# A change to a kernel

A Trainium2 kernel in Tile. Each change is traced through the code before it is run; then its result is given, and at the end why.

## The inputs

From the reference program:

~~~python
D_MODEL = 1024
BATCH = 1
SEQ = 1024
DEPTH = 1
DEC_BATCH = 8
DEC_SEQ = 8
PAST_LEN = 1024
PAGE_SIZE = 128
N_META = 16
ATTN_HEADS = 4
HEAD_DIM = 64
V_DIM = 2 * HEAD_DIM
ATTN_WIDTH = ATTN_HEADS * V_DIM
CONV_WIDTH = D_MODEL - ATTN_WIDTH
QK_COLS = ATTN_HEADS * 2 * HEAD_DIM
IN_COLS = 2 * QK_COLS + ATTN_WIDTH + 3 * CONV_WIDTH
CONV_K = 3
D_FF = 2816
Q_BLOCK = 128
RMS_EPS = 1e-6
SUBLN_EPS = 1e-5
NEG_INF = -1e30
kernel_name = "hymba_diffattn_shortconv_macaron_step"
_drawn_inputs = setup_inputs
def setup_inputs(seed: int = 0) -> dict:
    key = jax.random.key(seed)
    ks = jax.random.split(key, 32)
    n_pages = PAST_LEN // PAGE_SIZE
    n_used = DEC_BATCH * n_pages
    n_pool = n_used + n_used // 4
    f32 = jnp.float32
    def nrm(k, shape, scale):
        return jax.random.normal(k, shape, f32) * scale
    def gain(k):
        return 1.0 + nrm(k, (DEPTH, D_MODEL), 0.05)
    page_table = jax.random.permutation(ks[0], n_pool)[:n_used].reshape(DEC_BATCH, n_pages).astype(jnp.int32)
    return {
        "x_prompt": nrm(ks[1], (BATCH, SEQ, D_MODEL), 1.0),
        "x_sample": nrm(ks[2], (DEC_BATCH, DEC_SEQ, D_MODEL), 1.0),
        "cache_k": nrm(ks[3], (DEPTH, n_pool, PAGE_SIZE, ATTN_HEADS, 2, HEAD_DIM), 1.0),
        "cache_v": nrm(ks[4], (DEPTH, n_pool, PAGE_SIZE, ATTN_HEADS, V_DIM), 1.0),
        "state_conv": nrm(ks[5], (DEPTH, DEC_BATCH, CONV_K - 1, CONV_WIDTH), 1.0),
        "page_table": page_table,
        "meta_tokens": nrm(ks[6], (N_META, D_MODEL), 1.0),
        "ffn1_pre_g": gain(ks[7]),
        "ffn1_w_gate": nrm(ks[8], (DEPTH, D_MODEL, D_FF), D_MODEL ** -0.5),
        "ffn1_w_up": nrm(ks[9], (DEPTH, D_MODEL, D_FF), D_MODEL ** -0.5),
        "ffn1_w_down": nrm(ks[10], (DEPTH, D_FF, D_MODEL), D_FF ** -0.5),
        "ffn1_post_g": gain(ks[11]),
        "mix_pre_g": gain(ks[12]),
        "w_in": nrm(ks[13], (DEPTH, D_MODEL, IN_COLS), D_MODEL ** -0.5),
        "lambda_q1": nrm(ks[14], (DEPTH, HEAD_DIM), 0.1),
        "lambda_k1": nrm(ks[15], (DEPTH, HEAD_DIM), 0.1),
        "lambda_q2": nrm(ks[16], (DEPTH, HEAD_DIM), 0.1),
        "lambda_k2": nrm(ks[17], (DEPTH, HEAD_DIM), 0.1),
        "subln_g": 1.0 + nrm(ks[18], (DEPTH, V_DIM), 0.05),
        "conv_w": nrm(ks[19], (DEPTH, CONV_K, CONV_WIDTH), CONV_K ** -0.5),
        "w_out": nrm(ks[20], (DEPTH, D_MODEL, D_MODEL), D_MODEL ** -0.5),
        "mix_post_g": gain(ks[21]),
        "ffn2_pre_g": gain(ks[22]),
        "ffn2_w_gate": nrm(ks[23], (DEPTH, D_MODEL, D_FF), D_MODEL ** -0.5),
        "ffn2_w_up": nrm(ks[24], (DEPTH, D_MODEL, D_FF), D_MODEL ** -0.5),
        "ffn2_w_down": nrm(ks[25], (DEPTH, D_FF, D_MODEL), D_FF ** -0.5),
        "ffn2_post_g": gain(ks[26]),
    }
def setup_inputs(seed=0):
    import zlib
    import numpy as np
    out = dict(_drawn_inputs(seed))
    spreads = {}
    factors = {'lambda_q1': 8.0, 'subln_g': 2.692, 'ffn2_post_g': 3.556}
    for name, (base, spread) in spreads.items():
        noise = np.random.default_rng([zlib.crc32(name.encode()), seed]).standard_normal(out[name].shape)
        drawn = base * np.exp(spread * noise) if base else spread * noise
        out[name] = __import__('jax').numpy.asarray(drawn.astype(out[name].dtype))
    for name, factor in factors.items():
        out[name] = (out[name] * factor).astype(out[name].dtype)
    return out
~~~

## The kernel

This version passes the check below. Parts that the changes do not touch are left out, as marked.

~~~python
import math
from contextlib import ExitStack, contextmanager, nullcontext
import concourse.bass as bass
import concourse.tile as tile
from concourse import mybir
from concourse._compat import with_exitstack
F32 = mybir.dt.float32
F32R = mybir.dt.float32r
I32 = mybir.dt.int32
AF = mybir.ActivationFunctionType
ALU = mybir.AluOpType
AX = mybir.AxisListType
P = 128
D = 1024
C = D // P
N_META, SEQ = 16, 1024
TP = N_META + SEQ
DB, DT = 8, 8
TS = DB * DT
T = TP + TS
TG = [(0, 384), (384, 768), (768, 1104)]
H, DH, DV = 4, 64, 128
FF = 2816
NF = FF // P
BLOCKS = [2] * 11
PAGE, NPG = 128, 8
LAMBDA_INIT = 0.8 - 0.6 * math.exp(-0.0)
RMS_EPS, SUBLN_EPS = 1e-6, 1e-5
BW = 1104
K_ID, K_OND, K_ONV, K_MASK, K_MNEW, K_E, K_SEL, K_SGN = 0, 128, 256, 384, 896, 1536, 1568, 1600
K_W = 1602
@with_exitstack
def hybrid_step(ctx: ExitStack, tc: tile.TileContext, ins, outs, n_pool):
    nc = tc.nc
    pool = lambda name, bufs, space=None: ctx.enter_context(
        tc.tile_pool(name=name, bufs=bufs, **({"space": space} if space else {})))
    const = pool("const", 1)
    tmp = pool("tmp", 3)
    small = pool("small", 3)
    yp = pool("yp", 1)
    hs = pool("hs", 5)
    rawp = pool("raw", 2)
    dram = pool("dram", 1, bass.MemoryType.DRAM)
    def enter_pool(name, space=bass.MemoryType.SB):
        guard = tc.tile_pool(name=name, bufs=1, space=space, reuse_waits="tile")
        return guard, guard.__enter__()
    def enter_psum(name, **banks):
        guard, p = enter_pool(name, bass.MemoryType.PSUM)
        return guard, (p, banks)
    def leave(*guards):
        for g in guards:
            g.__exit__(None, None, None)
    MIX_BANKS = {"qk": 3, "fl": 2, "po": 2, "op": 1}
    MIX = {"qk": 9, "p": 6, "at": 5, "w": 4}
    FFN_BANKS = {"mm": 4, "dn": 3, "st": 1}
    ps_guard, psum = enter_psum("ps_in", **FFN_BANKS)
    act_guard, act = enter_pool("act_in")
    w_guard, wp = enter_pool("w_in")
    sync = nc.sync
    uid = [0]
    def nm(s):
        uid[0] += 1
        return f"{s}_{uid[0]}"
    def work(dt=F32):
        return hs.tile([P, BW], dt, tag="hs", name=nm("w"))
    def raw_tile(n=1024):
        return rawp.tile([P, BW], F32, tag="raw", name=nm("raw"))[:, :n]
    W_BUFS = [10]
    def w_tile():
        return wp.tile([P, 1024], F32R, tag="w", name=nm("w"), bufs=W_BUFS[0])
    def bank(tag):
        p, banks = psum
        return p.tile([P, 512], F32, tag=tag, name=nm(tag), bufs=banks[tag])
    cst = const.tile([P, K_W], F32, name="cst")
    sync.dma_start(cst, ins["consts"])
    ident = cst[:, K_ID:K_ID + P]
    onesD = cst[:, K_OND:K_OND + P]
    onesV = cst[:, K_ONV:K_ONV + P]
    gains = const.tile([P, 6, C], F32, name="gains")
    sync.dma_start(gains, ins["gains"])
    misc = const.tile([P, 13], F32, name="misc")
    sync.dma_start(misc, ins["misc"])
    lamv = tmp.tile([P, 4, DH], F32, tag="q", name="lamv", bufs=1)
    sync.dma_start(lamv, ins["lams"].to_broadcast([P, 4, DH]))
    pt = const.tile([1, DB * NPG], I32, name="pt")
    sync.dma_start(pt, ins["page_table"])
# ... lines 87 to 89 left out
    one = const.tile([1, 1], F32, name="one")
    nc.vector.memset(one, 1.0)
    sub_g = const.tile([P, 1], F32, name="sub_g")
    nc.vector.tensor_scalar(sub_g, misc[:, 12:13], 1.0 - LAMBDA_INIT, None, op0=ALU.mult)
    eps_r = const.tile([P, 1], F32, name="eps_r")
    nc.vector.memset(eps_r, RMS_EPS)
    eps_s = const.tile([P, 1], F32, name="eps_s")
    nc.vector.memset(eps_s, SUBLN_EPS)
    lt = tmp.tile([P, 2, DH], F32, tag="r", name="lt", bufs=2)
    nc.vector.tensor_tensor(lt, lamv[:, 0::2, :], lamv[:, 1::2, :], op=ALU.mult)
    ls = const.tile([P, 2], F32, name="ls")
    nc.vector.tensor_reduce(ls, lt, op=ALU.add, axis=AX.X)
    nc.scalar.activation(ls, ls, AF.Exp)
    lr = const.tile([P, 2], F32, name="lr")
    nc.vector.memset(lr[:, 0:1], 1.0)
    nc.vector.scalar_tensor_tensor(lr[:, 1:2], ls[:, 1:2], -LAMBDA_INIT, ls[:, 0:1],
                                   op0=ALU.add, op1=ALU.subtract)
    sgn = const.tile([P, 1], F32, name="sgn")
    nc.vector.scalar_tensor_tensor(sgn, cst[:, K_SGN + 1:K_SGN + 2], lr[:, 1:2],
                                   cst[:, K_SGN:K_SGN + 1], op0=ALU.mult, op1=ALU.add)
    x_spill = [dram.tile([P, C, b - a], F32, name=f"x_spill{i}") for i, (a, b) in enumerate(TG)]
    x_mid = [dram.tile([P, C, b - a], F32, name=f"x_mid{i}") for i, (a, b) in enumerate(TG)]
    qk_spill = dram.tile([8, P, 2, TP], F32, name="qk_spill")
    v_spill = dram.tile([H, P, 2, 9, DV], F32, name="v_spill")
    part_spill = [dram.tile([P, C, b - a], F32, name=f"part_spill{i}") for i, (a, b) in enumerate(TG)]
    oc_spill = dram.tile([8, P, T], F32, name="oc_spill")
    def split_unit(src, low_on):
        hi, lo = w_tile(), w_tile()
        raw = raw_tile()
        sync.dma_start(raw, src)
        nc.scalar.activation(hi, raw, AF.Copy)
        low_on.tensor_tensor(lo, raw, hi.bitcast(F32), op=ALU.subtract)
        return hi, lo
    last_pe = [None]
    def three(ps, lh, ll, rh, rl, first, last):
        nc.tensor.matmul(ps, lh, rh, start=first, stop=False)
        nc.tensor.matmul(ps, lh, rl, start=False, stop=False)
        last_pe[0] = nc.tensor.matmul(ps, ll, rh, start=False, stop=last).ins
    def in_turn(f, *args):
        with tc.issue_after(last_pe[0]):
            return f(*args)
    TMP = {"q": 1, "r": 2, "sq": 2, "ss": 3, "xr": 4}
    def temp(tag, n):
        return tmp.tile([P, 384], F32, tag=tag, name=nm(tag), bufs=TMP[tag])[:, :n]
    def rsqrt(r, ss_ps, n, eps_t, eps, load=True, on=nc.vector):
        q = temp("q", n)
        if load:
            tc.keep_in_program_order(nc.scalar.preload_act_table_set("natural_log_exp_and_others"))
        nc.scalar.activation(q, ss_ps, AF.Ln, bias=eps_t)
        nc.scalar.activation(r, q, AF.Exp, scale=-0.5)
        nc.scalar.activation(q, r, AF.Square)
        nc.vector.scalar_tensor_tensor(q, ss_ps, eps, q, op0=ALU.add, op1=ALU.mult)
        on.tensor_scalar(q, q, -0.5, 1.5, op0=ALU.mult, op1=ALU.add)
        on.tensor_tensor(r, r, q, op=ALU.mult)
        return r
    def sq_add(ss, src, first, n, on):
        if first:
            nc.scalar.activation(ss, src, AF.Square)
        else:
            s = temp("sq", n)
            nc.scalar.activation(s, src, AF.Square)
            on.tensor_tensor(ss, ss, s, op=ALU.add)
    def mean_r(r, ss, n):
        ps = bank("st")[:, :n]
        nc.tensor.matmul(ps, onesD, ss, start=True, stop=True)
        return rsqrt(r, ps, n, eps_r, RMS_EPS)
    def norm_r(i, ss):
        n = TG[i][1] - TG[i][0]
        return mean_r(const.tile([P, n], F32, tag=f"R{i}", name=nm("R"), bufs=1), ss, n)
    def act_tiles(i):
        n = TG[i][1] - TG[i][0]
        return (act.tile([P, C, n], F32R, tag=f"ah{i}", name=nm("ah")),
                act.tile([P, C, n], F32R, tag=f"al{i}", name=nm("al")))
    def y_tile(i):
        return yp.tile([P, C, TG[i][1] - TG[i][0]], F32, tag=f"y{i}", name=nm("y"))
    def split_gain(ah, al, x, c, g):
        gc = gains[:, g, c:c + 1]
        nc.scalar.activation(ah[:, c, :], x, AF.Copy, scale=gc)
        nc.vector.scalar_tensor_tensor(al[:, c, :], x, gc, ah[:, c, :].bitcast(F32), op0=ALU.mult, op1=ALU.subtract)
    AD = [1, 1, 0, 1, 1, 0, 1, 0]
    SQ = [1,0]*4
    def junction(i, y, ss, res, g_post, g_pre, dst):
        n = TG[i][1] - TG[i][0]
        xr = act.tile([P, C, n], F32, tag=f"ah{i}", name=nm("xr"), bufs=1)
        sync.dma_start(xr, res)
        r = mean_r(temp("r", n), ss, n)
        if g_pre is not None:
            ss2 = temp("ss", n)
            ah, al = act_tiles(i)
        for c in range(C):
            x = y[:, c, :]
            nc.vector.scalar_tensor_tensor(x, x, gains[:, g_post, c:c + 1], r, op0=ALU.mult, op1=ALU.mult)
            (nc.gpsimd if g_pre is not None or AD[c] else nc.vector).tensor_tensor(x, x, xr[:, c, :], op=ALU.add)
            if g_pre is not None:
                split_gain(ah, al, x, c, g_pre)
                sq_add(ss2, x, c == 0, n, nc.gpsimd if SQ[c] else nc.vector)
            elif c % 2:
                sync.dma_start(dst[:, c - 1:c + 1, :], y[:, c - 1:c + 1, :])
        if g_pre is None:
            yield None
        else:
            sync.dma_start(dst, y)
            yield ah, al
            yield norm_r(i, ss2)
    class Inputs:
        def __init__(self):
            self.of = [None] * 3
        def __getitem__(self, i):
            return self.of[i]
        def halves(self, i, gen):
            self.of[i] = next(gen)
        def rms(self, i, gen):
            self.of[i] += (next(gen),)
    def products(i, ws):
        ps = [bank("mm")[:, :TG[i][1] - TG[i][0]] for _ in ws]
        for c in range(C):
            s = slice(c * P, (c + 1) * P)
            for p_, w in zip(ps, ws):
                three(p_, w[0][:, s], w[1][:, s], a[i][0][:, c, :], a[i][1][:, c, :], c == 0, c == C - 1)
        return ps
    def meet(gens, run, n, tail):
# ... lines 211 to 224 left out
        for u in range(n):
            in_turn(run, 2, [u])
    def ffn(gens, pre, tail, w_gu, w_dn, g_post, g_pre, res, dst, fetch):
        ys = [y_tile(i) for i in range(3)]
        f0 = 0
        for b, nb in enumerate(BLOCKS):
# ... lines 231 to 234 left out
            hid = {}
            def gate(i, f, pg):
                t0, t1 = TG[i]
                g = sg[f][:, t0:t1]
                nc.vector.tensor_tensor(g, pg, a[i][2], op=ALU.mult)
                nc.scalar.activation(g, g, AF.Silu)
                nc.gpsimd.tensor_tensor(g, g, a[i][2], op=ALU.mult)
            def half(i, f, x):
                if (f, i) in hid:
                    n = TG[i][1] - TG[i][0]
                    return hid[f, i][:, x * n:(x + 1) * n]
                return hid[f][x][:, TG[i][0]:TG[i][1]]
            def up(i, f, pu):
                v = sg[f][:, TG[i][0]:TG[i][1]]
                hh, hl = half(i, f, 0), half(i, f, 1)
                nc.vector.tensor_tensor(v, v, pu, op=ALU.mult)
                nc.scalar.activation(hh, v, AF.Copy)
                nc.vector.tensor_tensor(hl, v, hh.bitcast(F32), op=ALU.subtract)
            def down(i, d):
                t0, t1 = TG[i]
                ps = bank("dn")[:, :t1 - t0]
                s = slice(d * P, (d + 1) * P)
                for f in fs:
                    three(ps, wd[f][0][:, s], wd[f][1][:, s], half(i, f, 0), half(i, f, 1), f == fs[0], f == fs[-1])
                if b == 0:
                    nc.scalar.activation(ys[i][:, d, :], ps, AF.Copy)
                else:
                    nc.vector.tensor_tensor(ys[i][:, d, :], ys[i][:, d, :], ps, op=ALU.add)
            def w_down(f):
                wd[f] = split_unit(w_dn[f * P:(f + 1) * P, :], nc.vector)
            if not last:
                todo = [(f, x) for f in fs for x in range(2)]
                if b == 0:
# ... lines 268 to 270 left out
                    pre.append(split_unit(w_gu[1, 0], nc.gpsimd))
                    def run(i, us):
                        for u, ps in zip(us, products(i, [pre[u] for u in us])):
                            f, x = head[u]
                            (gate, up)[x](i, f, ps)
# ... lines 276 to 302 left out
            def ups(i, f):
                hid[f, i] = work(F32R)
                up(i, f, products(i, [gu[f]])[0])
            def downs(i):
                n = TG[i][1] - TG[i][0]
                ss = temp("ss", n)
                for d in range(C):
                    down(i, d)
                    sq_add(ss, ys[i][:, d, :], d == 0, n, (nc.vector, nc.gpsimd)[d % 2])
                gens.append(junction(i, ys[i], ss, res[i], g_post, g_pre, dst[i]))
            def ended(i):
                if fetch:
                    nxt.halves(i, gens[i])
                else:
                    next(gens[i])
# ... lines 318 to 335 left out
    def enter(i):
        n = TG[i][1] - TG[i][0]
        x = y_tile(i)
        ah, al = act_tiles(i)
        ss = temp("ss", n)
        for c in range(C):
            sync.dma_start(x[:, c, :], ins[f"x{i}"][:, c, :])
            split_gain(ah, al, x[:, c, :], c, G_F1PRE)
            sq_add(ss, x[:, c, :], c == 0, n, nc.gpsimd)
        yield ah, al
        yield norm_r(i, ss)
# ... lines 347 to 353 left out
    w_in = ins["w_in"]
    extra = yp.tile([P, 2112], F32, tag="y2", name="extra")
    qs = extra[:, 0:1024].rearrange("p (h b q) -> p h b q", h=H, b=DB)
    ks = extra[:, 1024:1344].rearrange("p (h k) -> p h k", h=H)
    o_s = extra[:, 1344:1600].rearrange("p (h b q) -> p h b q", h=H, b=DB)
    v_new = extra[:80, 1600:2112]
    nc.gpsimd.memset(extra[:, 0:1024], 0.0)
    def proj(u):
        w = split_unit(w_in[u], nc.gpsimd)
        return lambda i: products(i, [w])[0]
    def prompt_part(i):
        return TG[i][0], min(TG[i][1], TP)
    def qk_part(i, x, ps):
        nc.vector.tensor_tensor(x[:, TG[i][0]:TG[i][1]], ps, a[i][2], op=ALU.mult)
    def store(u, x):
        h = u % 4
        if u < 8:
            hl = yp.tile([P, 2, TP], F32R, tag=f"y{u % 2}", name=nm("hl"))
# ... lines 372 to 374 left out
        if u < 4:
            for m in range(2):
                r = slice(m * DH, (m + 1) * DH)
                nc.vector.tensor_copy(qs[r, h, :, m * 8:m * 8 + 8], x[r, TP:T].rearrange("p (b q) -> p b q", b=DB))
        elif u < 8:
            nc.vector.tensor_copy(ks[:, h, :], x[:, T - 80:T])
            sync.dma_start(outs["k_t"][h], x[:, :T])
        else:
            sync.dma_start(outs["v_t"][h], x[:, :T])
            hl = yp.tile([P, 2, 9, DV], F32R, tag=f"y{u % 2}", name=nm("hl"))
            for j0, j1, n, rows in ((0, 4, P, P), (4, 8, P, P), (8, 9, 80, N_META)):
                ps = bank("dn")
                for j in range(j0, j1):
                    nc.tensor.transpose(ps[:n, (j - j0) * P:(j - j0 + 1) * P], x[:, j * P:j * P + n], ident)
                hi, lo = hl[:rows, 0, j0:j1, :], hl[:rows, 1, j0:j1, :]
                src = ps[:rows, :(j1 - j0) * P].rearrange("p (j e) -> p j e", j=j1 - j0)
                nc.scalar.activation(hi, src, AF.Copy)
                nc.vector.tensor_tensor(lo, src, hi.bitcast(F32), op=ALU.subtract)
            nc.scalar.activation(v_new[:, h * DV:(h + 1) * DV], ps[:80, :P], AF.Copy)
            sync.dma_start(v_spill[h, :, :, 0:8, :], hl[:, :, 0:8, :].bitcast(F32))
            sync.dma_start(v_spill[h, :N_META, :, 8, :], hl[:N_META, :, 8, :].bitcast(F32))
    def load_qk(h, new, got=(), n=6):
        got = list(got)
        for x in range(len(got), n):
            u, parts = ((h, (0, 1)), (4 + h, (0, 0)), (4 + h, (1, 1)))[x % 3]
            r = slice(x // 3 * DH, (x // 3 + 1) * DH)
            t = new()
            for half, part_ in enumerate(parts):
                sync.dma_start(t[half * DH:(half + 1) * DH, :].bitcast(F32), qk_spill[u, r, part_, :])
            got.append(t)
        return got
    def load_v(h):
        t = act.tile([P, 2, 9, DV], F32R, tag="vs", name=nm("vs"), bufs=2)
        sync.dma_start(t[:, :, 0:8, :].bitcast(F32), v_spill[h, :, :, 0:8, :])
        sync.dma_start(t[:N_META, :, 8, :].bitcast(F32), v_spill[h, :N_META, :, 8, :])
        return t[:, 0], t[:, 1]
    def conv_chunk(j):
        u = wp.tile([P, TP + 2], F32, tag="u", name=nm("u"), bufs=1)
        us = tmp.tile([P, DB, 10], F32, tag="us", name=nm("us"), bufs=1)
        nc.gpsimd.memset(u[:, 0:2], 0.0)
        sync.dma_start(us[:, :, 0:2], ins["state"][j])
        taps = [misc[:, j * 3 + t:j * 3 + t + 1] for t in range(3)]
        width = lambda i: TG[i][1] - TG[i][0]
        gate = [temp("xr", width(i)) for i in range(3)]
        for unit, x in ((16 + j, 0), (20 + j, 1)):
            get = proj(unit)
            for i in range(3):
                ps, g = get(i), gate[i]
                if x == 0:
                    nc.scalar.activation(g, ps, AF.Copy)
                    nc.gpsimd.tensor_tensor(g, g, a[i][2], op=ALU.mult)
                else:
                    nc.vector.tensor_tensor(g, g, ps, op=ALU.mult)
        get = proj(12 + j)
        for i in range(3):
            T0, T1 = TG[i]
            t0, t1 = prompt_part(i)
            n = t1 - t0
            R, g = a[i][2], gate[i]
            nc.gpsimd.tensor_tensor(u[:, 2 + t0:2 + t1], g[:, :n], R[:, :n], op=ALU.mult)
            y = temp("ss", T1 - T0)
            nc.vector.tensor_scalar(y[:, :n], u[:, t0:t1], taps[0], None, op0=ALU.mult)
            for t in (1, 2):
                nc.vector.scalar_tensor_tensor(y[:, :n], u[:, t0 + t:t1 + t], taps[t], y[:, :n], op0=ALU.mult, op1=ALU.add)
            if i == 2:
                v3 = lambda ap: ap.rearrange("p (b q) -> p b q", b=DB)
                nc.vector.tensor_tensor(us[:, :, 2:10], v3(g[:, n:n + TS]), v3(R[:, n:n + TS]), op=ALU.mult)
                yy = v3(y[:, n:n + TS])
                nc.vector.tensor_scalar(yy, us[:, :, 0:8], taps[0], None, op0=ALU.mult)
                for t in (1, 2):
                    nc.vector.scalar_tensor_tensor(yy, us[:, :, t:t + 8], taps[t], yy, op0=ALU.mult, op1=ALU.add)
            nc.gpsimd.tensor_tensor(y, y, R, op=ALU.mult)
            co = temp("xr", T1 - T0)
            nc.vector.tensor_tensor(co, y, get(i), op=ALU.mult)
            sync.dma_start(oc_spill[4 + j][:, T0:T1], co)
        sync.dma_start(outs["conv_p"][j], u[:, TP:TP + 2])
        sync.dma_start(outs["conv_s"][j], us[:, :, 8:10])
    def sub_norm(po, n, dst):
        sq = temp("sq", n)
        nc.scalar.activation(sq, po, AF.Square)
        ps = bank("po")[:, :n]
        nc.tensor.matmul(ps, onesV, sq, start=True, stop=True)
        r = rsqrt(temp("r", n), ps, n, eps_s, SUBLN_EPS, load=False, on=nc.gpsimd)
        o = temp("xr", n)
        nc.vector.scalar_tensor_tensor(o, po, sub_g, r, op0=ALU.mult, op1=ALU.mult)
        sync.dma_start(dst, o)
    def prompt_jobs(h, qk):
        pairs = {}
        def scores(qi):
            (q1, kh, kl), _ = [qk[h][0][x::3] for x in range(3)], None
            rows = N_META if qi == 0 else P
            q0 = 0 if qi == 0 else N_META + (qi - 1) * P
            nk = N_META + qi * P
            npc = -(-nk // 512)
            cuts = [(nk * x // npc) // 16 * 16 for x in range(npc)] + [nk]
            p = [act.tile([P, TP], F32, tag="p", name=nm("p"), bufs=MIX["p"]) for _ in range(2)]
            mx = small.tile([P, 2, 4], F32, tag="mx", name=nm("mx"), bufs=4)
            for m in range(2):
                for x in range(npc):
                    k0, k1 = cuts[x], cuts[x + 1]
                    ps = bank("qk")[:rows, :k1 - k0]
                    lt = q1[m][:, q0:q0 + rows]
                    nc.tensor.matmul(ps, lt, kh[m][:, k0:k1], start=True, stop=False)
                    last_pe[0] = nc.tensor.matmul(ps, lt, kl[m][:, k0:k1], start=False, stop=True).ins
                    if x == npc - 1:
                        if qi == 0:
                            mk = cst[:rows, K_MASK + 384:K_MASK + 384 + rows]
                        else:
                            mk = cst[:rows, K_MASK + 512 - (k1 - k0):K_MASK + 512]
                    else:
                        mk = cst[:rows, K_MASK:K_MASK + 1].to_broadcast([rows, k1 - k0])
                    nc.vector.tensor_tensor_reduce(p[m][:rows, k0:k1], ps, mk, scale=DH ** -0.5, scalar=-3e38,
                                                   op0=ALU.add, op1=ALU.max, accum_out=mx[:rows, m, x:x + 1])
            return rows, nk, npc, p, mx
        def weights(got):
            rows, nk, npc, p, mx = got
            nm_ = small.tile([P, 2], F32, tag="nm", name=nm("nm"))
            nc.vector.tensor_reduce(nm_[:rows], mx[:rows, :, :npc], op=ALU.max, axis=AX.X, negate=True)
            sm = small.tile([P, 2], F32, tag="sm", name=nm("sm"))
            for m in (1, 0):
                nc.scalar.activation(p[m][:rows, :nk], p[m][:rows, :nk], AF.Exp, bias=nm_[:rows, m:m + 1],
                                     accum_out=sm[:rows, m:m + 1])
            nc.vector.reciprocal(sm[:rows], sm[:rows])
            nc.vector.tensor_tensor(sm[:rows], sm[:rows], lr[:rows], op=ALU.mult)
            nc.gpsimd.tensor_scalar(p[1][:rows, :nk], p[1][:rows, :nk], sm[:rows, 1:2], 1.0, op0=ALU.mult, op1=ALU.mult)
            nc.vector.scalar_tensor_tensor(p[0][:rows, :nk], p[0][:rows, :nk], sm[:rows, 0:1], p[1][:rows, :nk],
                                           op0=ALU.mult, op1=ALU.add)
            return p[0]
        def halves(pr):
            qa, qb = 2 * pr + 1, 2 * pr + 2
            lead = N_META if pr == 0 else 0
            new = lambda: act.tile([P, 1088], F32R, tag="at", name=nm("at"), bufs=MIX["at"])
# ... lines 507 to 518 left out
        def flip(aw, qi):
            pr = max(qi - 1, 0) // 2
            rows = N_META if qi == 0 else P
            if qi == 0 or (qi % 2 and pr):
                halves(pr)
            tiles = pairs[pr]
            off = 0 if qi == 0 else (N_META if pr == 0 else 0) + (qi - 1) % 2 * P
            def out(ps, j0, n, kr):
                for j in range(j0, j0 + n, 2):
                    m = min(2, j0 + n - j)
                    src = ps[:kr, (j - j0) * P:(j - j0 + m) * P].rearrange("p (j q) -> p j q", q=P)[:, :, :rows]
                    t = tiles[j // 2]
                    dh, dl = t[:kr, 0:m, off:off + rows], t[:kr, 2:2 + m, off:off + rows]
                    nc.scalar.activation(dh, src, AF.Copy)
                    nc.vector.tensor_tensor(dl, src, dh.bitcast(F32), op=ALU.subtract)
            for j0 in range(0, qi, 4):
                js = range(j0, min(j0 + 4, qi))
                ps = bank("fl")
                for j in js:
                    nc.tensor.transpose(ps[:, (j - j0) * P:(j - j0) * P + rows], aw[:rows, j * P:(j + 1) * P],
                                        ident[:rows, :rows])
                out(ps, j0, len(js), P)
            ps = bank("fl")
            nc.tensor.transpose(ps[:N_META, :rows], aw[:rows, qi * P:qi * P + N_META], ident[:rows, :rows])
            t = tiles[qi // 2]
            dh, dl = t[:N_META, qi % 2, off:off + rows], t[:N_META, 2 + qi % 2, off:off + rows]
            nc.scalar.activation(dh, ps[:N_META, :rows], AF.Copy)
            nc.vector.tensor_tensor(dl, ps[:N_META, :rows], dh.bitcast(F32), op=ALU.subtract)
            if qi and qi % 2 == 0:
                w = 272 if pr == 0 else 256
                po = bank("po")[:, :w]
                for j in range(qi + 1):
                    t, jj = tiles[j // 2], j % 2
                    kr = N_META if j == qi else P
                    vh, vl = qk[h][1]
                    three(po, vh[:kr, j, :], vl[:kr, j, :], t[:kr, jj, :w], t[:kr, 2 + jj, :w],
                          j == 0, j == qi)
                c0 = 0 if pr == 0 else N_META + pr * 256
                sub_norm(po, w, oc_spill[h][:, c0:c0 + w])
        return [(lambda _, qi=qi: scores(qi), weights, lambda aw, qi=qi: flip(aw, qi)) for qi in range(9)]
    places, paged = {}, []
    def page(pg, cache, tag):
        if tag not in places:
            t = yp.tile([P, 6, 512], F32, tag={"kp": "y0", "vp": "y1"}[tag], name=nm(tag))
            places[tag] = [t[:, n, :] for n in range(6)] + [None] * 3
        t = places[tag].pop(0)
        places[tag].append(t)
        if t is None:
            t = wp.tile([P, 512], F32, tag=tag, name=nm(tag), bufs=3)
        paged.append(sync.dma_start(t, cache[bass.ds(pg, 1)].rearrange("o p f -> (o p) f")).ins)
        return t
    def sample_jobs(b):
        vt_ = []
        def scores(_):
            p = wp.tile([P, BW], F32, tag="p", name=nm("p"), bufs=2)
            with tc.issue_after(paged[-2 * NPG - 1]) if b > 1 else nullcontext():
                pgs = [sync.value_load(pt[0:1, b * NPG + g:b * NPG + g + 1], min_val=0, max_val=n_pool - 1)
                       for g in range(NPG)]
            kt = [page(pg, ins["cache_k"], "kp") for pg in pgs]
            mx = small.tile([P, 2, 4], F32, tag="mx", name=nm("mx"), bufs=4)
            for x in range(3):
                ps = bank("sa")
                n = 512 if x < 2 else 80
                if x < 2:
                    for g in range(4):
                        for h in range(H):
                            nc.tensor.matmul(ps[32 * h:32 * h + 32, g * P:(g + 1) * P], qs[:, h, b, :],
                                             kt[4 * x + g][:, h * P:(h + 1) * P],
                                             start=True, stop=True, tile_position=(0, 32 * h))
                    mk = cst[:, K_MASK:K_MASK + 1].to_broadcast([P, n])
                else:
                    for h in range(H):
                        nc.tensor.matmul(ps[32 * h:32 * h + 32, :80], qs[:, h, b, :], ks[:, h, :],
                                         start=True, stop=True, tile_position=(0, 32 * h))
                    mk = cst[:, K_MNEW + b * 80:K_MNEW + b * 80 + 80]
                nc.vector.tensor_tensor_reduce(p[:, 512 * x:512 * x + n], ps[:, :n], mk, scale=DH ** -0.5, scalar=-3e38,
                                               op0=ALU.add, op1=ALU.max, accum_out=mx[:, 0, x:x + 1])
            vt_.extend(page(pg, ins["cache_v"], "vp") for pg in pgs)
            return p, mx
        def weights(got):
            p, mx = got
            nm_ = small.tile([P, 2], F32, tag="nm", name=nm("nm"))
            nc.vector.tensor_reduce(nm_[:, 0:1], mx[:, 0, :3], op=ALU.max, axis=AX.X, negate=True)
            sm = small.tile([P, 2], F32, tag="sm", name=nm("sm"))
            nc.scalar.activation(p[:, :1104], p[:, :1104], AF.Exp, bias=nm_[:, 0:1], accum_out=sm[:, 0:1])
            nc.vector.reciprocal(sm[:, 0:1], sm[:, 0:1])
            nc.vector.tensor_tensor(sm[:, 0:1], sm[:, 0:1], sgn, op=ALU.mult)
            comb = small.tile([P, 32], F32, tag="comb", name=nm("comb"), bufs=2)
            nc.vector.tensor_scalar(comb, cst[:, K_E:K_E + 32], sm[:, 0:1], None, op0=ALU.mult)
            ps = bank("sa")
            for j in range(9):
                kr = P if j < 8 else 80
                nc.tensor.matmul(ps[:kr, 32 * j:32 * j + 32], p[:, P * j:P * j + kr], comb, start=True, stop=True)
            at = wp.tile([P, 9, 32], F32, tag="sat", name=nm("sat"), bufs=1)
            nc.vector.tensor_copy(at[:, 0:8, :], ps[:, 0:256].rearrange("p (j q) -> p j q", q=32))
            nc.vector.tensor_copy(at[:80, 8, :], ps[:80, 256:288])
            return at
        def values(at):
            pv = bank("sa")
            for r in range(2):
                for g in range(4):
                    j = 4 * r + g
                    nc.tensor.matmul(pv[32 * g:32 * g + 32, :], at[:, j, :], vt_[j],
                                     start=(r == 0), stop=(r == 1 and g > 0), tile_position=(0, 32 * g))
            nc.tensor.matmul(pv[0:32, :], at[:80, 8, :], v_new, start=False, stop=True, tile_position=(0, 0))
            ob = wp.tile([P, 512], F32, tag="ob", name=nm("ob"), bufs=1)
            nc.scalar.activation(ob, pv, AF.Copy)
            return ob
        def gather(ob):
            ps = bank("sa")
            for h in range(H):
                nc.tensor.matmul(ps[:, h * 8:h * 8 + 8], ob[:, h * DV:(h + 1) * DV], cst[:, K_SEL + 8 * h:K_SEL + 8 * h + 8],
                                 start=True, stop=True)
            nc.vector.tensor_copy(o_s[:, :, b, :], ps[:, :32].rearrange("p (h q) -> p h q", h=H))
            if b == DB - 1:
                sub_norm(o_s.rearrange("p h b q -> p (h b q)"), 256,
                         oc_spill[0:4, :, TP:T].rearrange("h p t -> p h t"))
        return [scores, weights, values, gather]
    xq = [work() for _ in range(4)]
    pre += [split_unit(w_in[u], nc.gpsimd) for u in (2, 3)]
    def run(i, us):
        for u, ps in zip(us, products(i, [pre[u] for u in us])):
            qk_part(i, xq[u], ps)
    meet(gens, run, 4, tail)
    for u in range(12):
        if u >= 4:
            xq.append(work())
            get = proj(u)
            for i in range(3):
                qk_part(i, xq[u], get(i))
        store(u, xq[u])
    leave(w_guard, ps_guard)
    ps_guard, psum = enter_psum("ps_conv", mm=4, sa=2, po=2)
    w_guard, wp = enter_pool("w_conv")
    W_BUFS[0] = 4
    tc.keep_in_program_order(nc.scalar.preload_act_table_set("natural_log_exp_and_others"))
    running, todo = [], [sample_jobs(b) for b in range(DB)]
    def advance(running, new):
        nxt = []
        for job, got in running + [(j, None) for j in new]:
            got = job[0](got)
            if job[1:]:
                nxt.append((job[1:], got))
        return nxt
    ahead = load_qk(0, lambda: work(F32R)[:, :TP], n=5)
    for j in range(4):
        for _ in range(2):
            running = advance(running, [todo.pop(0)])
            running = advance(running, [])
        conv_chunk(j)
    while running:
        running = advance(running, [])
    leave(w_guard, act_guard, ps_guard)
    ps_guard, psum = enter_psum("ps_mix", **MIX_BANKS)
    act_guard, act = enter_pool("mix")
    w_guard, wp = enter_pool("w_mix")
    new_qk = lambda: act.tile([P, TP], F32R, tag="qk", name=nm("qk"), bufs=MIX["qk"])
    w_out = ins["w_out"]
    mc = [yp.tile([P, C, b - a_], F32R, tag=f"y{i}", name=nm("mc")) for i, (a_, b) in enumerate(TG)]
    wc, loaded = {}, [None]
    def split_mix(m, raw, chunk, lo_on):
        for i, (t0, t1) in enumerate(TG):
            hi, lo = m[i][:, chunk, :], m[i][:, 4 + chunk, :]
            nc.scalar.activation(hi, raw[:, t0:t1], AF.Copy)
            lo_on.tensor_tensor(lo, raw[:, t0:t1], hi.bitcast(F32), op=ALU.subtract)
    def half_products(ps, w, m):
        for k in range(4):
            s = slice(k * P, (k + 1) * P)
            three(ps, w[0][:, s], w[1][:, s], m[:, k, :], m[:, 4 + k, :], k == 0, k == 3)
    def conv_part(d, i):
        if not wc:
            for k in range(4):
                raw = raw_tile(T)
                sync.dma_start(raw, oc_spill[4 + k])
                split_mix(mc, raw, k, (nc.gpsimd, nc.vector)[k % 2])
        if d not in wc:
            hi, lo = [wp.tile([P, 512], F32R, tag="w", name=nm("w"), bufs=MIX["w"]) for _ in range(2)]
            raw = raw_tile(512)
            loaded[0] = sync.dma_start(raw, w_out[1, d // 2, :, d % 2 * 512:d % 2 * 512 + 512]).ins
            nc.scalar.activation(hi, raw, AF.Copy)
            nc.gpsimd.tensor_tensor(lo, raw, hi.bitcast(F32), op=ALU.subtract)
            wc[d] = hi, lo
        n = TG[i][1] - TG[i][0]
        ps = bank("op")[:, :n]
        half_products(ps, wc[d], mc[i])
        t = temp("ss", n)
        nc.scalar.activation(t, ps, AF.Copy)
        sync.dma_start(part_spill[i][:, d, :], t)
    todo = [(d, i) for d in range(C) for i in range(3)]
    qk = {0: (load_qk(0, new_qk, ahead), load_v(0))}
    jobs = [job for h in range(H) for job in prompt_jobs(h, qk)]
    for step, job in enumerate(jobs):
        if step % 9 == 4 and step // 9 + 1 < H:
            with tc.issue_after(loaded[0]):
                qk[step // 9 + 1] = load_qk(step // 9 + 1, new_qk), load_v(step // 9 + 1)
        running = advance(running, [job])
        while len(todo) * len(jobs) > 24 * (len(jobs) - step - 1):
            in_turn(conv_part, *todo.pop(0))
    while running:
        running = advance(running, [])
    leave(w_guard, act_guard, ps_guard)
    ps_guard, psum = enter_psum("ps_out", **FFN_BANKS)
    w_guard, wp = enter_pool("w_out")
    act_guard, act = enter_pool("act_out")
    W_BUFS[0] = 10
    wo = [split_unit(w_out[0, x], nc.gpsimd) for x in range(4)]
    ma = [act.tile([P, C, b - a_], F32R, tag=f"al{i}", name=nm("ma"), bufs=1) for i, (a_, b) in enumerate(TG)]
    ys = [y_tile(i) for i in range(3)]
    for y, part_ in zip(ys, part_spill):
        sync.dma_start(y, part_)
    for i, (t0, t1) in enumerate(TG):
        raw = act.tile([P, C, t1 - t0], F32, tag=f"ah{i}", name=nm("raw"), bufs=1)
        for k0, k1 in ((0, 3), (3, 4)):
            sync.dma_start(raw[:, k0:k1, :], oc_spill[k0:k1, :, t0:t1].rearrange("h p t -> p h t"))
            hi, lo = ma[i][:, k0:k1, :], ma[i][:, 4 + k0:4 + k1, :]
            nc.scalar.activation(hi, raw[:, k0:k1, :], AF.Copy)
# ... lines 735 to 740 left out
        for ds in (range(0, 4), range(4, 8)):
# ... lines 742 to 759 left out
def _launch(arrays, n_pool):
    import concourse.bacc as bacc
    nc = bacc.Bacc("TRN2", target_bir_lowering=False, num_devices=1)
    ins = {k: nc.dram_tensor(f"in_{k}", v.shape, mybir.dt.from_np(v.dtype), kind="ExternalInput").ap()
           for k, v in arrays.items()}
    shapes = {"k_t": (H, P, T), "v_t": (H, P, T), "conv_p": (4, P, 2), "conv_s": (4, P, DB, 2)}
    shapes |= {f"y{i}": (P, C, b - a) for i, (a, b) in enumerate(TG)}
    outs = {k: nc.dram_tensor(f"out_{k}", s, F32, kind="ExternalOutput").ap() for k, s in shapes.items()}
    with tile.TileContext(nc, schedule_with_timeline_sim=True) as tc:
        hybrid_step(tc, ins, outs, n_pool)
    return nc
# ... lines 771 to 789 left out
    n_pool = i["cache_k"].shape[1]
# ... lines 791 to 817 left out
    arrays, n_pool = _lay_out(np, {k: np.asarray(v) for k, v in inputs.items()})
# ... lines 819 to 822 left out
    kt = g("k_t").transpose(2, 0, 1).reshape(T, H, 2, DH)
# ... lines 824 to 831 left out
~~~

## The check

Each version is built for the chip and then run in the instruction-level simulator with its race detector on. The run must end, and the outputs must be finite and agree with the reference within bounds. A version can fail by a data race, a semaphore race, a deadlock, NaN or inf, wrong values, a read of memory that it has not written, or a refusal by the build. The simulator fills memory that was never written with NaN and refuses most reads of bytes that still belong to an earlier tile. Tile gives a tile its slot at its first write; tiles of one tag take their slots in the order in which the code first writes them, while other ready work may be reordered; a deadlock over slots is found when the kernel is built.

## Change 1, to the kernel above

~~~diff
--- before.py
+++ after.py
@@ -57,6 +57,10 @@
     act_guard, act = enter_pool("act_in")
     w_guard, wp = enter_pool("w_in")
     sync = nc.sync
+    in_order = [False]
+    def dma(dst, src):
+        ins_ = sync.dma_start(dst, src)
+        return tc.keep_in_program_order(ins_) if in_order[0] else ins_
     uid = [0]
     def nm(s):
         uid[0] += 1
@@ -116,7 +120,7 @@
     def split_unit(src, low_on):
         hi, lo = w_tile(), w_tile()
         raw = raw_tile()
-        sync.dma_start(raw, src)
+        dma(raw, src)
         nc.scalar.activation(hi, raw, AF.Copy)
         low_on.tensor_tensor(lo, raw, hi.bitcast(F32), op=ALU.subtract)
         return hi, lo
@@ -167,11 +171,17 @@
         nc.scalar.activation(ah[:, c, :], x, AF.Copy, scale=gc)
         nc.vector.scalar_tensor_tensor(al[:, c, :], x, gc, ah[:, c, :].bitcast(F32), op0=ALU.mult, op1=ALU.subtract)
     AD = [1, 1, 0, 1, 1, 0, 1, 0]
-    SQ = [1,0]*4
+    SQ = [1, 1, 0, 0, 0, 0, 0, 0]
     def junction(i, y, ss, res, g_post, g_pre, dst):
         n = TG[i][1] - TG[i][0]
-        xr = act.tile([P, C, n], F32, tag=f"ah{i}", name=nm("xr"), bufs=1)
-        sync.dma_start(xr, res)
+        if g_pre is None:
+            xr = act.tile([P, C, n], F32, tag=f"ah{i}", name=nm("xr"), bufs=1)
+            sync.dma_start(xr, res)
+            xs = [xr[:, c, :] for c in range(C)]
+        else:
+            xs = [temp("xr", n) for _ in range(C)]
+            for c in range(C):
+                sync.dma_start(xs[c], res[:, c, :])
         r = mean_r(temp("r", n), ss, n)
         if g_pre is not None:
             ss2 = temp("ss", n)
@@ -179,7 +189,7 @@
         for c in range(C):
             x = y[:, c, :]
             nc.vector.scalar_tensor_tensor(x, x, gains[:, g_post, c:c + 1], r, op0=ALU.mult, op1=ALU.mult)
-            (nc.gpsimd if g_pre is not None or AD[c] else nc.vector).tensor_tensor(x, x, xr[:, c, :], op=ALU.add)
+            (nc.gpsimd if g_pre is not None or AD[c] else nc.vector).tensor_tensor(x, x, xs[c], op=ALU.add)
             if g_pre is not None:
                 split_gain(ah, al, x, c, g_pre)
                 sq_add(ss2, x, c == 0, n, nc.gpsimd if SQ[c] else nc.vector)
@@ -400,7 +410,7 @@
             r = slice(x // 3 * DH, (x // 3 + 1) * DH)
             t = new()
             for half, part_ in enumerate(parts):
-                sync.dma_start(t[half * DH:(half + 1) * DH, :].bitcast(F32), qk_spill[u, r, part_, :])
+                dma(t[half * DH:(half + 1) * DH, :].bitcast(F32), qk_spill[u, r, part_, :])
             got.append(t)
         return got
     def load_v(h):
@@ -408,16 +418,23 @@
         sync.dma_start(t[:, :, 0:8, :].bitcast(F32), v_spill[h, :, :, 0:8, :])
         sync.dma_start(t[:N_META, :, 8, :].bitcast(F32), v_spill[h, :N_META, :, 8, :])
         return t[:, 0], t[:, 1]
+    later, ahead = [], []
+    conv_units = [x + j for j in range(4) for x in (16, 20, 12)]
+    def conv_unit():
+        if conv_units:
+            ahead.append(split_unit(w_in[conv_units.pop(0)], nc.gpsimd))
+        w = ahead.pop(0)
+        return lambda i: in_turn(products, i, [w])[0]
     def conv_chunk(j):
         u = wp.tile([P, TP + 2], F32, tag="u", name=nm("u"), bufs=1)
         us = tmp.tile([P, DB, 10], F32, tag="us", name=nm("us"), bufs=1)
         nc.gpsimd.memset(u[:, 0:2], 0.0)
-        sync.dma_start(us[:, :, 0:2], ins["state"][j])
+        dma(us[:, :, 0:2], ins["state"][j])
         taps = [misc[:, j * 3 + t:j * 3 + t + 1] for t in range(3)]
         width = lambda i: TG[i][1] - TG[i][0]
         gate = [temp("xr", width(i)) for i in range(3)]
-        for unit, x in ((16 + j, 0), (20 + j, 1)):
-            get = proj(unit)
+        for x in range(2):
+            get = conv_unit()
             for i in range(3):
                 ps, g = get(i), gate[i]
                 if x == 0:
@@ -425,7 +442,8 @@
                     nc.gpsimd.tensor_tensor(g, g, a[i][2], op=ALU.mult)
                 else:
                     nc.vector.tensor_tensor(g, g, ps, op=ALU.mult)
-        get = proj(12 + j)
+                yield
+        get = conv_unit()
         for i in range(3):
             T0, T1 = TG[i]
             t0, t1 = prompt_part(i)
@@ -446,9 +464,11 @@
             nc.gpsimd.tensor_tensor(y, y, R, op=ALU.mult)
             co = temp("xr", T1 - T0)
             nc.vector.tensor_tensor(co, y, get(i), op=ALU.mult)
-            sync.dma_start(oc_spill[4 + j][:, T0:T1], co)
-        sync.dma_start(outs["conv_p"][j], u[:, TP:TP + 2])
-        sync.dma_start(outs["conv_s"][j], us[:, :, 8:10])
+            later.append(lambda co=co, T0=T0, T1=T1: dma(oc_spill[4 + j][:, T0:T1], co))
+            if i < 2:
+                yield
+        later.append(lambda: (dma(outs["conv_p"][j], u[:, TP:TP + 2]), dma(outs["conv_s"][j], us[:, :, 8:10])))
+        yield
     def sub_norm(po, n, dst):
         sq = temp("sq", n)
         nc.scalar.activation(sq, po, AF.Square)
@@ -565,16 +585,19 @@
         places[tag].append(t)
         if t is None:
             t = wp.tile([P, 512], F32, tag=tag, name=nm(tag), bufs=3)
-        paged.append(sync.dma_start(t, cache[bass.ds(pg, 1)].rearrange("o p f -> (o p) f")).ins)
+        paged.append(dma(t, cache[bass.ds(pg, 1)].rearrange("o p f -> (o p) f")).ins)
         return t
     def sample_jobs(b):
-        vt_ = []
+        def load_k():
+            with tc.issue_after(paged[-2 * NPG - 1]) if b > 1 else nullcontext():
+                pages[b] = [sync.value_load(pt[0:1, b * NPG + g:b * NPG + g + 1], min_val=0, max_val=n_pool - 1)
+                            for g in range(NPG)]
+            kt.extend(page(pg, ins["cache_k"], "kp") for pg in pages[b])
+        def load_v():
+            vt.extend(page(pg, ins["cache_v"], "vp") for pg in pages[b])
+        kt, vt, pages = [], [], {}
         def scores(_):
             p = wp.tile([P, BW], F32, tag="p", name=nm("p"), bufs=2)
-            with tc.issue_after(paged[-2 * NPG - 1]) if b > 1 else nullcontext():
-                pgs = [sync.value_load(pt[0:1, b * NPG + g:b * NPG + g + 1], min_val=0, max_val=n_pool - 1)
-                       for g in range(NPG)]
-            kt = [page(pg, ins["cache_k"], "kp") for pg in pgs]
             mx = small.tile([P, 2, 4], F32, tag="mx", name=nm("mx"), bufs=4)
             for x in range(3):
                 ps = bank("sa")
@@ -588,12 +611,11 @@
                     mk = cst[:, K_MASK:K_MASK + 1].to_broadcast([P, n])
                 else:
                     for h in range(H):
-                        nc.tensor.matmul(ps[32 * h:32 * h + 32, :80], qs[:, h, b, :], ks[:, h, :],
-                                         start=True, stop=True, tile_position=(0, 32 * h))
+                        last_pe[0] = nc.tensor.matmul(ps[32 * h:32 * h + 32, :80], qs[:, h, b, :], ks[:, h, :],
+                                                      start=True, stop=True, tile_position=(0, 32 * h)).ins
                     mk = cst[:, K_MNEW + b * 80:K_MNEW + b * 80 + 80]
                 nc.vector.tensor_tensor_reduce(p[:, 512 * x:512 * x + n], ps[:, :n], mk, scale=DH ** -0.5, scalar=-3e38,
                                                op0=ALU.add, op1=ALU.max, accum_out=mx[:, 0, x:x + 1])
-            vt_.extend(page(pg, ins["cache_v"], "vp") for pg in pgs)
             return p, mx
         def weights(got):
             p, mx = got
@@ -608,7 +630,8 @@
             ps = bank("sa")
             for j in range(9):
                 kr = P if j < 8 else 80
-                nc.tensor.matmul(ps[:kr, 32 * j:32 * j + 32], p[:, P * j:P * j + kr], comb, start=True, stop=True)
+                last_pe[0] = nc.tensor.matmul(ps[:kr, 32 * j:32 * j + 32], p[:, P * j:P * j + kr], comb,
+                                              start=True, stop=True).ins
             at = wp.tile([P, 9, 32], F32, tag="sat", name=nm("sat"), bufs=1)
             nc.vector.tensor_copy(at[:, 0:8, :], ps[:, 0:256].rearrange("p (j q) -> p j q", q=32))
             nc.vector.tensor_copy(at[:80, 8, :], ps[:80, 256:288])
@@ -618,22 +641,23 @@
             for r in range(2):
                 for g in range(4):
                     j = 4 * r + g
-                    nc.tensor.matmul(pv[32 * g:32 * g + 32, :], at[:, j, :], vt_[j],
+                    nc.tensor.matmul(pv[32 * g:32 * g + 32, :], at[:, j, :], vt[j],
                                      start=(r == 0), stop=(r == 1 and g > 0), tile_position=(0, 32 * g))
-            nc.tensor.matmul(pv[0:32, :], at[:80, 8, :], v_new, start=False, stop=True, tile_position=(0, 0))
+            last_pe[0] = nc.tensor.matmul(pv[0:32, :], at[:80, 8, :], v_new, start=False, stop=True,
+                                          tile_position=(0, 0)).ins
             ob = wp.tile([P, 512], F32, tag="ob", name=nm("ob"), bufs=1)
             nc.scalar.activation(ob, pv, AF.Copy)
             return ob
         def gather(ob):
             ps = bank("sa")
             for h in range(H):
-                nc.tensor.matmul(ps[:, h * 8:h * 8 + 8], ob[:, h * DV:(h + 1) * DV], cst[:, K_SEL + 8 * h:K_SEL + 8 * h + 8],
-                                 start=True, stop=True)
+                last_pe[0] = nc.tensor.matmul(ps[:, h * 8:h * 8 + 8], ob[:, h * DV:(h + 1) * DV],
+                                              cst[:, K_SEL + 8 * h:K_SEL + 8 * h + 8], start=True, stop=True).ins
             nc.vector.tensor_copy(o_s[:, :, b, :], ps[:, :32].rearrange("p (h q) -> p h q", h=H))
             if b == DB - 1:
                 sub_norm(o_s.rearrange("p h b q -> p (h b q)"), 256,
                          oc_spill[0:4, :, TP:T].rearrange("h p t -> p h t"))
-        return [scores, weights, values, gather]
+        return [scores, weights, values, gather], load_k, load_v
     xq = [work() for _ in range(4)]
     pre += [split_unit(w_in[u], nc.gpsimd) for u in (2, 3)]
     def run(i, us):
@@ -652,7 +676,6 @@
     w_guard, wp = enter_pool("w_conv")
     W_BUFS[0] = 4
     tc.keep_in_program_order(nc.scalar.preload_act_table_set("natural_log_exp_and_others"))
-    running, todo = [], [sample_jobs(b) for b in range(DB)]
     def advance(running, new):
         nxt = []
         for job, got in running + [(j, None) for j in new]:
@@ -660,14 +683,32 @@
             if job[1:]:
                 nxt.append((job[1:], got))
         return nxt
-    ahead = load_qk(0, lambda: work(F32R)[:, :TP], n=5)
-    for j in range(4):
-        for _ in range(2):
-            running = advance(running, [todo.pop(0)])
-            running = advance(running, [])
-        conv_chunk(j)
-    while running:
-        running = advance(running, [])
+    in_order[0] = True
+    ahead.append(split_unit(w_in[conv_units.pop(0)], nc.gpsimd))
+    samples = [sample_jobs(b) for b in range(DB)]
+    samples[0][1]()
+    samples[0][2]()
+    state, qk0, due = {}, [], []
+    def stage(b, x):
+        state[b] = in_turn(samples[b][0][x], state.get(b))
+        if x in (0, 2) and b + 1 < DB:
+            later.append(samples[b + 1][1 + x // 2])
+    turns = [(0, 0), None]
+    for b in range(DB):
+        turns += [(b + 1, 0)] * (b < DB - 1) + [(b, x) for x in (1, 2, 3)]
+    for n, _ in enumerate(g for j in range(4) for g in conv_chunk(j)):
+        for f in due:
+            f()
+        due, later[:] = later[:], []
+        if n and turns:
+            turn = turns.pop(0)
+            if turn:
+                stage(*turn)
+        if 24 <= n < 29:
+            qk0 = load_qk(0, lambda: work(F32R)[:, :TP], qk0, n - 23)
+    for f in due + later:
+        f()
+    in_order[0] = False
     leave(w_guard, act_guard, ps_guard)
     ps_guard, psum = enter_psum("ps_mix", **MIX_BANKS)
     act_guard, act = enter_pool("mix")
@@ -705,7 +746,8 @@
         nc.scalar.activation(t, ps, AF.Copy)
         sync.dma_start(part_spill[i][:, d, :], t)
     todo = [(d, i) for d in range(C) for i in range(3)]
-    qk = {0: (load_qk(0, new_qk, ahead), load_v(0))}
+    qk = {0: (load_qk(0, new_qk, qk0), load_v(0))}
+    running = []
     jobs = [job for h in range(H) for job in prompt_jobs(h, qk)]
     for step, job in enumerate(jobs):
         if step % 9 == 4 and step // 9 + 1 < H:
~~~

### Trace

1. Hunks in order.
- `dma` helper: `sync.dma_start`, passed through `tc.keep_in_program_order` when `in_order[0]` is set.
- `split_unit`: the load of tag "raw" uses `dma`.
- `SQ`: engine choice for the `ss2` adds changes.
- `junction`: with `g_pre`, the residual moves from one `ah{i}` tile to eight tiles of tag "xr" (4 slots).
- `load_qk`: uses `dma`.
- `conv_chunk`: becomes a generator; weights come from `conv_unit`; stores of `co`, `u` and `us` are put on `later`.
- `page`/`sample_jobs`: K and V loads are split out as `load_k` and `load_v`; `last_pe` is recorded.
- Driver: a loop over `conv_chunk` generators runs `due`, `stage` and `load_qk`, with `in_order[0] = True`.
- Mix: `qk0` replaces `ahead`; `running = []`.

2. `SQ`. `SQ[0]` is unused, because `c == 0` takes the Square path. The other entries choose between GpSimd and Vector for SBUF-only adds, which both engines may do.

3. `junction`, eight "xr" tiles over four slots. Do tiles 4 to 7 ever get slots? `xs[4]` is first written by a DMA that needs the slot of `xs[0]`, which is released after `tensor_tensor(x, x, xs[0], op=ALU.add)`. That add needs `y`, `r` and `xs[0]`, and none of these depends on `xs[4]`. These DMAs run with `in_order[0]` False, so other loads can pass them while they wait. Tiles 5 to 7 follow the same chain one add later. Width is at most 384, the width of the "xr" tiles. The `ah` tile is first written by `split_gain`, and no `xr` now holds its slot. No cycle here. The ffn body is partly left out.

4. `conv_unit`, weight slots. `W_BUFS[0] = 4` gives two hi/lo pairs. Before the loop, unit 16 is split. Call 0 splits unit 20 and pops 16, filling all four slots. Call 1 splits unit 12, whose tiles need the slots of unit 16; the three `get(i)` of unit 16 already stand earlier in the code. Call 2 splits unit 17 onto the slots of unit 20. On the last call `conv_units` is empty and one pair remains to pop. The order is 16+j, 20+j, 12+j, which matches `x = 0`, `x = 1` and the final multiply. The rotation holds.

5. Sample pages. `samples[0][1]()` and `samples[0][2]()` load K and V of batch 0. `stage(b, 0)` queues `load_k` of b+1 after the matmuls that read K of b; `stage(b, 2)` queues `load_v` of b+1 after the values matmuls. At `load_k` of batch 2, `paged` holds k0, v0, k1, which is 24 entries, and `paged[-17]` is index 7, which exists. `pages[b]` is set by `load_k` before `load_v` reads it. `turns` has 2 + 7 + 24 = 33 entries and n runs 1 to 35, so all are taken. `page` reads `.ins` from what `keep_in_program_order` returns; that return value is not shown.

6. "p" tiles, 2 slots: `(b+1, 0)` precedes `(b, 1)`, so two are live at once. `(2, 0)` comes after `(0, 1)` to `(0, 3)`, and the last readers of p for batch 0 are the `comb` matmuls in `(0, 1)`. Two slots suffice.

7. Yield counts in `conv_chunk`. The x loops give six yields (n = 0 to 5), i = 0 gives n = 6, i = 1 gives n = 7, and the last `yield` gives n = 8. So chunk j covers n = 9j to 9j+8, 36 in all. A callable put on `later` before yield n is moved to `due` in body n and run in body n+1, because `for f in due` stands before `due, later[:] = later[:], []`.

8. The `co` tiles. Those of i = 0, 1, 2 are stored in bodies 7, 8 and 9. When chunk 1 first writes `gate[0]` (before body 9), the old gates have had their last reads and the stores of co 0 and co 1 are already written, so free slots exist. The lambda binds `co`, `T0`, `T1`; `j`, `u`, `us` belong to each generator's own frame, so no late binding arises.

9. The `us` and `u` tiles, with one slot each: `us = tmp.tile([P, DB, 10], F32, tag="us", ..., bufs=1)` and `u = wp.tile(..., tag="u", ..., bufs=1)`. Is their last read written before the next chunk's first write? Their last reads are in `later.append(lambda: (dma(outs["conv_p"][j], u[:, TP:TP + 2]), dma(outs["conv_s"][j], us[:, :, 8:10])))`, appended just before yield 8. Body 8 runs the old `due` (the store of co 1) and only moves this lambda into `due`. Then the iteration resumes: generator 0 ends and generator 1 runs to its first yield, n = 9. On the way it issues `nc.gpsimd.memset(u[:, 0:2], 0.0)` and `dma(us[:, :, 0:2], ins["state"][j])` for chunk 1. Only body 9 issues chunk 0's `conv_p` and `conv_s` stores. The order in the code is therefore: new `us` written, then old `us` read.

10. Could the scheduler turn that round? The new `us` takes its slot at its first write, the state DMA. A tile is released after all its accessors, including the `conv_s` store of chunk 0, so the state DMA needs that store first. But `in_order[0]` is True throughout the loop, so both DMAs go through `tc.keep_in_program_order` on `sync`, and the state DMA stands first. If all that `sync` is given between the two is kept as well, the store must follow the state DMA, and the state DMA must follow the store: a cycle. There the new `u` is caught too: its `memset` waits for `conv_p`, which is then kept behind the same state DMA.

11. Does some path avoid it? Chunk 0 has no earlier `us`, so it passes; at n = 8 to 9, body 9 first runs `load_k` of batch 3, whose value loads are not kept; at 17 to 18, and again at 26 to 27, all that `sync` is given between the state DMA and the stores is kept. In the former kernel the two stores ended `conv_chunk` itself, ahead of the next chunk's allocation. Nothing in the change gives `us` a second slot.

12. `load_qk` with `n - 23` for n = 24 to 28 adds one tile a time to five, and the mix phase continues from `got` of length 5. This part is consistent.

13. Weighing: steps 3 to 8 and 12 show nothing failing, apart from the unseen return value in step 5. Steps 9 to 11 give a cycle that no schedule can break, met at the start of the third conv chunk. Slot waits are resolved while the kernel is built, so the forecast is that the build reports a deadlock over the slot of `us` (or `u`), before any value is computed.

Verdict before the run: it deadlocks (chance of passing: 5 in 100).

### Result

The version deadlocked.

~~~text
DeadlockException: Deadlock detected!
Tile u_1055_9607 (needed by I-9609, InstMemset from kernel.py::431) is waiting for a slot of tag 'u' of pool 'w_conv' (bufs=1); all of that tag's slots are held by u_984_8867.
Tile us_1056_9608 (needed by I-9610, InstDMACopy from kernel.py::62) is waiting for a slot of tag 'us' of pool 'tmp' (bufs=1); all of that tag's slots are held by us_985_8868.
If the tiles on a line above must be live at the same time, raise bufs= for their tag or give some of them another tag.
  line 861, in kernel: nc = _launch(arrays, n_pool)
  line 810, in _launch: with tile.TileContext(nc, schedule_with_timeline_sim=True) as tc:
~~~

## Trying a fix

Steps 9 and 10 found it. Memset I-9609 wants u_1055's slot, held by u_984; state load I-10's counterpart, I-9610, wants us_1056's, held by us_985. The repair must write each chunk's first writes after body 9(j+1), where the preceding chunk's deferred stores stand.

~~~diff
--- before.py
+++ after.py
@@ -429,6 +429,4 @@
         u = wp.tile([P, TP + 2], F32, tag="u", name=nm("u"), bufs=1)
         us = tmp.tile([P, DB, 10], F32, tag="us", name=nm("us"), bufs=1)
-        nc.gpsimd.memset(u[:, 0:2], 0.0)
-        dma(us[:, :, 0:2], ins["state"][j])
         taps = [misc[:, j * 3 + t:j * 3 + t + 1] for t in range(3)]
         width = lambda i: TG[i][1] - TG[i][0]
@@ -445,4 +443,6 @@
                 yield
         get = conv_unit()
+        nc.gpsimd.memset(u[:, 0:2], 0.0)
+        dma(us[:, :, 0:2], ins["state"][j])
         for i in range(3):
             T0, T1 = TG[i]
~~~

Chunk 1 now first writes u and us after yield 14, while chunk 0's stores are issued in body 9; chunks 2 and 3 repeat this. All uses of u and us still follow their first writes, and no slot is added. A hidden risk remains: value loads for batch 2 wait only for the last K page of batch 0, so up to 24 page registers may be live. Chance of passing: 80 in 100.

The patched version passed the check.

The run confirms that the order of the stores and the next first writes was the fault, and that no second one lay behind it in the simulator; the patched version was not run on a chip. Two slips in the cause: "I-10's counterpart" names nothing in the message, and "must" is too strong, since issuing the stores before the next chunk would also do. With `j` the chunk's own number, as in `conv_chunk(j)`, the preceding chunk's stores stand in body 9j; 9(j+1) fits only where j numbers the preceding chunk. The patch cures the fault and keeps the deferral. It gives up the early state load.

## Why change 1 failed

The rule that decides the case: a slot passes to the next tile of its tag only after the old tile's last use, and a DMA kept in program order cannot pass one that stands before it where all that its engine is given between the two is kept too. With one slot for `us`, the old tile's deferred store and the new tile's state load each needed the other first.

Before the change the two stores ended `conv_chunk` itself, ahead of the next chunk's first write.

On a chip. The build stops while the instructions are being ordered, so no program exists and nothing reaches a chip.

The trace in hindsight. Steps 9 and 10 decided it, and both waiting tiles in the message are of the two tags that they name, those of chunk 2. The message does not print the program-order leg or the chunk boundary; that leg rests on the code and on the name of `keep_in_program_order`, whose body is not printed.

Step 3 leaned on the partly omitted ffn, and step 5 left open what `keep_in_program_order` returns. The patched version leaves `junction` and `page` as the change wrote them and passes, so neither stopped it. The rotations of weights, pages, "p" tiles and `co` in steps 4 to 8 were built and run there too, with only the first writes of `u` and `us` moved.

To carry over. When a change defers a tile's last read and also pins DMAs to program order, check for each tag with n slots that a pinned last use stands ahead of every pinned instruction that waits, directly or through other work, for the first write of the tile n places later in the tag.
